# A change to a kernel

A Trainium2 kernel in Tile. Each change is traced through the code before it is run; then its result is given, and at the end why.

## The inputs

From the reference program:

~~~python
D_MODEL = 1024
BATCH = 1
SEQ = 128
DEPTH = 2
DEC_BATCH = 1
DEC_SEQ = 256
PAST_LEN = 128
GRID_W = 64
H_A = 8
KV_A = 2
HD_A = 64
H_B = 8
NOPE_B = 64
ROPE_B = 32
VD_B = 64
KV_RANK = 256
D_RNN = 1024
RNN_BLOCKS = 8
RNN_BS = D_RNN // RNN_BLOCKS
RNN_CONV = 4
RNN_PAD = (2, 1)
RG_C = 8.0
D_FF = 2816
FFN_CONV = 3
FFN_PAD = (1, 1)
N_BRANCH = 3
Q_BLOCK = 128
ROPE_THETA = 10000.0
EPS = 1e-6
QA_W = H_A * HD_A
KA_W = KV_A * HD_A
QB_W = H_B * (NOPE_B + ROPE_B)
IN_SECTIONS = (QA_W, KA_W, KA_W, QB_W, KV_RANK, ROPE_B, D_RNN, D_RNN, N_BRANCH * D_MODEL)
IN_SPLITS = tuple(sum(IN_SECTIONS[:i + 1]) for i in range(len(IN_SECTIONS) - 1))
IN_WIDTH = sum(IN_SECTIONS)
kernel_name = 'hybrid_flow_gqa_mla_rglru_convffn_step'
~~~

The reference program's inputs, by name, type and shape:

~~~text
x_prompt: float32 [1, 128, 1024]
x_sample: float32 [1, 256, 1024]
c: float32 [1, 1024]
cache_gqa_k: float32 [1, 2, 128, 2, 64]
cache_gqa_v: float32 [1, 2, 128, 2, 64]
cache_mla_ckv: float32 [1, 2, 128, 256]
cache_mla_krope: float32 [1, 2, 128, 32]
state_rglru_fwd: float32 [1, 2, 1024]
state_rglru_bwd: float32 [1, 2, 1024]
c_ctx: float32 [1024]
w_ada: float32 [2, 1024, 6144]
b_ada: float32 [2, 6144]
g_pre_mix: float32 [2, 1024]
g_post_mix: float32 [2, 1024]
g_pre_ffn: float32 [2, 1024]
g_post_ffn: float32 [2, 1024]
w_in: float32 [2, 1024, 6944]
g_qa: float32 [2, 64]
g_ka: float32 [2, 64]
g_ckv: float32 [2, 256]
w_uk: float32 [2, 256, 512]
w_uv: float32 [2, 256, 512]
conv_rnn_w: float32 [2, 4, 1024]
conv_rnn_b: float32 [2, 1024]
w_rg: float32 [2, 2, 8, 128, 128]
b_rg: float32 [2, 2, 1024]
w_ig: float32 [2, 2, 8, 128, 128]
b_ig: float32 [2, 2, 1024]
lam: float32 [2, 2, 1024]
w_oa: float32 [2, 512, 1024]
w_ob: float32 [2, 512, 1024]
w_oc: float32 [2, 1024, 1024]
w_out: float32 [2, 1024, 1024]
w_up: float32 [2, 1024, 5632]
conv_ffn_w: float32 [2, 3, 5632]
conv_ffn_b: float32 [2, 5632]
w_down: float32 [2, 2816, 1024]
~~~

## The kernel

This version passes the check below. Parts that the changes do not touch are left out, as marked.

~~~python
import contextlib
import heapq
import concourse.bass as bass
import concourse.tile as tile
from concourse import mybir
F32 = mybir.dt.float32
F32R = mybir.dt.float32r
I32 = mybir.dt.int32
AF = mybir.ActivationFunctionType
ALU = mybir.AluOpType
AX = mybir.AxisListType
D = 1024
KD = D // 128
DEPTH = 2
# ... lines 15 to 17 left out
TOK = (0, 130, 258)
# ... lines 19 to 23 left out
NRAW, NW = 4, 4
NPEND = {"out": 8, "dn": 4}
BUDGET = {"kva": 2.5, "qa": 2.5, "xr": 2.0, "yr": 2.4, "wg": 1.2, "glw": 2.4, "ckr": 3.0, "qb": 3.0}
EVENTS = {"oc": 2, "qb": 1, "gl": 1, "oa": 1, "uk": 1}
C_QA, C_KA, C_VA, C_QB, C_CKV, C_KR, C_XR, C_YR, C_GL = 0, 512, 640, 768, 1536, 1792, 1824, 2848, 3872
MCOLS = (("gpm", 8), ("gpf", 8), ("bsh1", 8), ("bsc1", 8), ("bsh2", 8), ("bsc2", 8))
PCOLS = (("crw", 32), ("crb", 8), ("brg", 16), ("big", 16), ("st", 16), ("cfw", 132), ("cfb", 44))
def _offsets(cols):
    off, o = {}, 0
    for n, w in cols:
        off[n] = o
        o += w
# ... lines 36 to 48 stand in the diff
    for i, it in enumerate(items):
        out.append(it)
        while k < len(extra) and (k + 1) * n <= (i + 1) * len(extra):
            out.append(extra[k])
# ... lines 53 to 66 stand in the diff
        w1 += [("xr", l, a), ("xr", l, b), ("yr", l, a), ("yr", l, b),
               ("gl", l, 2, a), ("wg", l, a), ("gl", l, 2, b), ("wg", l, b)]
    s += fill(w1, ada(l, "gt1", "m2a") if l == 0 else [])
    s += [("ckr", l, k) for k in range(4)]
    s += [("qb", l, 0, k) for k in range(4)]
    s += [("oc", l, m) for m in range(KD)]
    s += [("uv", l), ("uk", l, 0)]
    am = []
    for m in range(KD):
        am += [("gl", l, 0, m), ("oa", l, m)]
    for i, it in enumerate(am):
# ... lines 78 to 83 left out
    for m in range(KD):
        bm += [("gl", l, 1, m), ("ob", l, m)]
    s += fill(bm, ada(l, "m2b"))
    s += [("out", l, k) for k in range(KD)]
    s += ada(l, "gt2") + [("norm2", l)]
# ... lines 89 to 91 left out
    s += fill(up, ada(l + 1, "m1a", "m1b", "gt1") if more else [])
    s += [("dn", l, k) for k in range(KF)]
    s += (ada(l + 1, "m2a") if more else []) + [("norm1", l + 1)]
# ... lines 95 to 99 left out
    return s
NO_UNIT = ("norm1", "norm2")
def units_of(items):
    offs, o = [], 0
    for it in items:
        if it[0] in NO_UNIT:
            continue
        offs.append((it, o))
# ... lines 108 to 114 stand in the diff
    TABLES = {AF.Exp: "e", AF.Tanh: "t", AF.Sigmoid: "s", AF.Sqrt: "q", AF.Gelu_apprx_tanh: "g"}
    TABLE, SWEEPS = 1283, 12
    def __init__(self):
        self.ops, self.mem, self.turns, self.bank, self.main, self.joined = [], {}, {}, {}, False, None
        self.table = self.last = None
    def engine(self, name, e):
        plan = self
        class Proxy:
            def __getattr__(self, method):
                f = getattr(e, method)
                return lambda *args, **kw: plan.add(name, method, f, args, kw)
# ... lines 126 to 148 left out
    def cost(self, eng, method, kw, outs, ins):
        n = self.size(outs[0])
        aps = sum(isinstance(kw.get(k), bass.AP) for k in ("scale", "bias", "scalar", "scalar1", "scalar2", "initial"))
        psum = any(a.space == bass.MemoryType.PSUM for a in outs + ins)
        if eng == "PE":
# ... lines 154 to 158 left out
        if eng == "ACT":
            return 0.833 * n + (50 if psum else 94) + 94 * aps + (95 if "accum_out" in kw else 0)
        if eng == "POOL":
# ... lines 162 to 166 left out
    def add(self, eng, method, f, args, kw):
        outs = [kw[k] for k in ("out", "accum_out") if kw.get(k) is not None]
# ... lines 169 to 173 left out
        if op is not None and op.calls:
            assert op.eng == eng
            op.calls.append((f, args, kw))
            op.dur += self.cost(eng, method, kw, outs, ins)
            self.depend(op, outs, ins)
            return
        if op is None:
            op = Op()
        op.i, op.eng, op.calls, op.after, op.before = len(self.ops), eng, [(f, args, kw)], [], {}
        op.dma, op.main = method == "dma_start", self.main
        op.dur = 4.0 * self.size(outs[0]) * 128 / self.DMA_RATE if op.dma else self.cost(eng, method, kw, outs, ins)
        op.slow = eng == "ACT" and any(isinstance(kw.get(k), bass.AP) for k in ("scale", "bias"))
        self.ops.append(op)
# ... lines 187 to 195 left out
    def behind(self, op, i, wait):
        if i != op.i:
            if i not in op.before:
                self.ops[i].after.append(op.i)
            op.before[i] = wait or op.before.get(i, False)
    def depend(self, op, outs, ins):
        before = {}
        for write, aps in ((False, ins), (True, outs)):
            for ap in aps:
                self.touch(op.i, ap, write, before)
                if ap.space == bass.MemoryType.PSUM:
                    for b in {g // 512 for r in self.spans(ap)[0] for g in r}:
                        turns = self.turns.get(b, [])
                        before.update({i: True for i, e in turns if e != op.eng})
                        self.turns[b] = [t for t in turns if t[1] == op.eng] + [(op.i, op.eng)]
        for i in before:
            self.behind(op, i, True)
        if op.eng == "PE":
# ... lines 214 to 218 left out
    def join(self):
        self.joined = Op()
        self.joined.calls = None
        yield
        self.joined = None
    def touch(self, me, ap, write, before):
        runs, p0, p1 = self.spans(ap)
        mem = self.mem.setdefault(ap.tensor.name, {})
        for a, b in runs:
            for g in range(a // self.GRAIN, b // self.GRAIN + 1):
                ga, gb = max(a, g * self.GRAIN), min(b, g * self.GRAIN + self.GRAIN - 1)
                keep = []
                for e in mem.get(g, ()):
                    o, w, x, y, q0, q1 = e
                    if (write or w) and x <= gb and ga <= y and q0 < p1 and p0 < q1:
                        before[o] = True
                        if write and ga <= x and y <= gb and p0 <= q0 and q1 <= p1:
# ... lines 236 to 239 left out
    def lag(self, p, s):
        if p.dma:
            return self.DMA_LAT
        if not s.before[p.i] or p.eng == s.eng == "PE":
            return 0
        return 275 if s.eng == "PE" else 200 if p.eng == "PE" else 200 if s.slow else 135
    def sweep(self, rank, back):
        ops = self.ops
        free, future, ready = {}, {}, {}
        for op in ops:
            op.left, op.at = len(op.after if back else op.before), 0.0
            if op.eng not in free:
                free[op.eng], future[op.eng], ready[op.eng] = 0.0, [], []
            if not op.left:
                heapq.heappush(future[op.eng], (0.0, op.i))
        start, todo = [0.0] * len(ops), len(ops)
        while todo:
# ... lines 257 to 260 left out
            op = ops[heapq.heappop(ready[e])[1]]
            start[op.i] = t
            free[e] = t + op.dur
            for i in (op.before if back else op.after):
                s = ops[i]
                s.at = max(s.at, free[e] + (self.lag(s, op) if back else self.lag(op, s)))
                s.left -= 1
                if not s.left:
                    heapq.heappush(future[s.eng], (s.at, i))
            todo -= 1
        end = max(free.values())
        return [end - start[op.i] - op.dur for op in ops] if back else start, end
    def order(self):
        ops = self.ops
        now, rank = 0.0, [None] * len(ops)
        for op in ops:
            if op.eng == "PE":
                if True:
                    rank[op.i] = now
                now += op.dur
        for op in reversed(ops):
            late = now if rank[op.i] is None else rank[op.i]
            for i in op.after:
                late = min(late, rank[i] - op.dur - self.lag(op, ops[i]))
            rank[op.i] = late
# ... lines 286 to 295 stand in the diff
            f(*args, **kw)
    def emit(self):
        for op in self.order():
            self.issue(op)
def trunk(tc, I, O, depth=DEPTH):
    nc = tc.nc
    with tc.tile_pool(name="sb", bufs=1) as sb, tc.tile_pool(name="ps", bufs=1, space=bass.MemoryType.PSUM) as pp:
        def t(name, shape, dtype=F32):
            return sb.tile([128] + shape, dtype, name=name)
        B = dict(
            PS=pp.tile([128, 8, 512], F32, name="PS"),
            FA=t("FA", [13344]), RA=t("RA", [19040], F32R), HH=t("HH", [KD, NT], F32R), HL=t("HL", [KD, NT], F32R),
            RAW=t("RAW", [NRAW, WIDTH]), WH=t("WH", [NW, WIDTH], F32R), WL=t("WL", [NW, WIDTH], F32R),
            PARM=t("PARM", [DEPTH, NMOD]), PAR=t("PAR", [NPAR]), GV=t("GV", [384]), CST=t("CST", [512]),
            CS=t("CS", [KD, 32]), MOD=t("MOD", [DEPTH, 4, 2, KD]), GEV=t("GEV", [256]), RG=t("RG", [2, DEPTH * 16]),
            NST=t("NST", [16]), SM=t("SM", [256]), XS=tc.dram_tile([3, 128, D], F32, name="x_spill"),
            AS=tc.dram_tile([2 * DEPTH, 128, 256], F32, name="a_spill"))
        plan = Plan()
        _emit(plan, plan.engine("POOL", nc.gpsimd), plan.engine("DVE", nc.vector), plan.engine("ACT", nc.scalar),
              plan.engine("PE", nc.tensor), plan.engine("SP", nc.sync), I, O, depth, B)
        with tc.manual_schedule():
            plan.emit()
def _emit(plan, G, V, A, PE, SP, I, O, depth, B):
    PS, FA, RA, HH, HL, RAW, WH, WL = (B[k] for k in ("PS", "FA", "RA", "HH", "HL", "RAW", "WH", "WL"))
    PARM, PAR, GV, CST, CS, MOD, GEV, RG, NST, SM, XS, AS = (
        B[k] for k in ("PARM", "PAR", "GV", "CST", "CS", "MOD", "GEV", "RG", "NST", "SM", "XS", "AS"))
# ... lines 322 to 332 left out
    def fa(o, *shape):
        return view(FA, o, shape)
# ... lines 335 to 338 left out
    OCH, OCL = ra(0, KD, NT), ra(3088, KD, NT)
    OAH, OAL = ra(6176, 4, NT), ra(7720, 4, NT)
    OBH, OBL = ra(9264, 4, NT), ra(10808, 4, NT)
# ... lines 342 to 351 left out
    P = fa(0, 896)
    PT = [fa(896 + 896 * i, 896) for i in range(3)]
    TG = [fa(3584, NT), fa(3970, NT)]
    TMP = fa(4356, NT)
    T3 = [[[fa(386 * (6 * i + 3 * d + q), NT) for q in range(3)] for d in range(2)] for i in range(2)]
    ACC = fa(4742, KD, NT)
    SCR = [fa(7830, 512), fa(8342, 512)]
    QA = fa(8854, 3, 512)
    VA = fa(10390, 4, 128)
    VB = fa(8854, 4, 512)
    KA = fa(10902, 3, 128)
    CKC = fa(11286, 128)
    U = [fa(11414, NT), fa(11800, NT)]
    YG = [fa(o, NT) for o in (12186, 12572, 7830, 8216)]
    KRT = fa(7830, 512)
    CKS = fa(8342, 2, 128)
    RT = fa(8598, 128)
    CKV = fa(10902, 3, 256)
    KR = fa(11670, 3, 32)
    QB = fa(11766, 3, 384)
    EV = fa(12958, 256)
    X = fa(0, 3, D)
    JUNK = fa(3072, 512)
# ... lines 375 to 383 stand in the diff
    PR = fa(7058, NT)
    LAM = fa(11414, DEPTH * 16)
    IDN = CST[:, 0:128]
    TAB_A = CST[:, 128:384].rearrange("p (t s d) -> p t s d", t=2, s=2)
    TAB_B = CST[:, 384:512].rearrange("p (t s d) -> p t s d", t=2, s=2)
    def par(name, i):
        o = POFF[name] + i
        return PAR[:, o:o + 1]
    SMN = 248
    HALF = SM[:, SMN:SMN + 8]
    smo = [0]
    def small(n):
        if smo[0] + n > SMN:
# ... lines 397 to 400 left out
    def split(hi, lo, src):
        A.activation(out=hi, in_=src, func=AF.Copy)
        V.tensor_tensor(out=lo, in0=src, in1=f(hi), op=ALU.subtract)
# ... lines 404 to 407 left out
    def rsq_many(v, n):
        y, xh, t = small(n), small(n), small(n)
        V.tensor_scalar(out=y.bitcast(I32), in0=v.bitcast(I32), scalar1=-0.5, scalar2=float(0x5F3759DF),
                        op0=ALU.mult, op1=ALU.add)
        V.tensor_scalar(out=xh, in0=v, scalar1=-0.5, scalar2=None, op0=ALU.mult)
        for _ in range(3):
            V.tensor_tensor(out=t, in0=y, in1=y, op=ALU.mult)
            V.tensor_tensor(out=t, in0=t, in1=xh, op=ALU.mult)
            V.scalar_tensor_tensor(out=y, in0=t, scalar=1.5, in1=y, op0=ALU.add, op1=ALU.mult)
        return y
    items = all_items(depth)
    units, _ = units_of(items)
    nu = len(units)
    where = {}
    for n, it in enumerate(items):
        where[it] = n
    uidx = {u: i for i, (u, _) in enumerate(units)}
    spare = {}
    for l in range(depth):
        for k, o in enumerate((6176, 12352, 14400, 8224, 10272)):
            spare[uidx["out", l, k]] = (o, where["ob", l, 1 + 2 * k if k < 3 else KD - 1])
        spare[uidx["dn", l, KF - 4]] = (16984, where["dn", l, KF - 8])
    order = [i for i, (u, _) in enumerate(units) if u[0] != "ada" and i not in spare]
    sidx = {i: j for j, i in enumerate(order)}
    def freed(i):
        u = units[i][0]
        n = {"out": KD, "dn": KF}.get(u[0])
        if n and u[2] >= n - NPEND[u[0]]:
            u = (u[0], u[1], n - 1)
        return where[u]
    need, soon = [], 0
    begin, later = {}, {}
    for i, (u, _) in enumerate(units):
        if u in FIRST:
            begin[i] = fa(FIRST[u], WIDTH)
        elif u[0] == "ada" and u[2:] in LATER and (u[1] or u[2] == "gt2"):
            begin[i] = fa(LATER[u[2:]], WIDTH)
# ... lines 445 to 451 stand in the diff
        else:
            need.append((where[u] - 2, i))
    dorder = [i for _, i in sorted(need)]
    dpos = {i: d for d, i in enumerate(dorder)}
    sorder = [i for i in dorder if i in sidx or i in spare]
    ring = {"dma": 0, "split": 0, "used": 0, "sdone": 0, "item": -1}
    done, ready = [False] * nu, [False] * nu
    def place(i):
# ... lines 460 to 462 left out
        return WH[:, sidx[i] % NW], WL[:, sidx[i] % NW]
    def raw(i):
        return RAW[:, dpos[i] % NRAW]
    def fetch(i, dst):
        u, off = units[i]
        w = unit_width(u)
        SP.dma_start(out=dst[:, 0:w], in_=I["wstream"][off:off + 128 * w].rearrange("(p w) -> p w", p=128))
    def feed():
        moved = True
        while moved:
            moved = False
            d = ring["dma"]
            if d < len(dorder) and (d < NRAW or done[dorder[d - NRAW]]):
                fetch(dorder[d], RAW[:, d % NRAW])
                ring["dma"] += 1
                moved = True
            j = ring["split"]
            if j < len(sorder) and dpos[sorder[j]] < ring["dma"]:
                i = sorder[j]
                if ring["item"] >= spare[i][1] if i in spare else sidx[i] < ring["sdone"] + NW:
                    w = unit_width(units[i][0])
                    wh, wl = place(i)
                    split(wh[:, 0:w], wl[:, 0:w], raw(i)[:, 0:w])
                    done[i] = ready[i] = True
                    ring["split"] += 1
                    moved = True
    def take():
# ... lines 490 to 496 left out
        assert dpos[i] < ring["dma"]
# ... lines 498 to 510 left out
    def mm3(out, lh, ll, rh, rl, start, stop):
        with plan.join():
            PE.matmul(out, lhsT=lh, rhs=rh, start=start, stop=False)
            PE.matmul(out, lhsT=lh, rhs=rl, start=False, stop=False)
            PE.matmul(out, lhsT=ll, rhs=rh, start=False, stop=stop)
    def fm(out, wh, wl, xh, xl, nk):
        wh = wh[:, 0:nk * 128].rearrange("p (k m) -> p k m", k=nk)
        wl = wl[:, 0:nk * 128].rearrange("p (k m) -> p k m", k=nk)
        plan.main = True
        for k in range(nk):
            mm3(out, wh[:, k], wl[:, k], xh[:, k], xl[:, k], k == 0, k == nk - 1)
        plan.main = False
    def tm(outs, wh, wl, k, w0, n, xh, xl, start, stop, tiles=(0, 1, 2)):
        plan.main = True
        for t in tiles:
            c0 = TOK[t]
            mm3(outs[t], xh[:, k, c0:c0 + 128], xl[:, k, c0:c0 + 128], wh[:, w0:w0 + n], wl[:, w0:w0 + n], start, stop)
        plan.main = False
    def start_constants():
        SP.dma_start(out=X[:, 0], in_=I["x0"][:, 0])
        A.dma_start(out=CS[:, :, 0:2], in_=I["cc"])
        SP.dma_start(out=X[:, 1], in_=I["x0"][:, 1])
        SP.dma_start(out=X[:, 2], in_=I["x0"][:, 2])
        A.dma_start(out=CST, in_=I["cst"])
        A.dma_start(out=PARM, in_=I["parm"])
        SP.dma_start(out=LAM, in_=I["lam"])
        V.memset(CS[:, :, 2:32], 0.0)
        V.memset(HALF, -0.5)
        V.memset(f(HH[:, :, 128:130]), 0.0)
        V.memset(f(HL[:, :, 128:130]), 0.0)
        sg = small(16).rearrange("p (k i) -> p k i", k=KD)
        A.activation(out=sg, in_=CS[:, :, 0:2], func=AF.Tanh, scale=0.5)
        V.scalar_tensor_tensor(out=sg, in0=sg, scalar=1.0, in1=CS[:, :, 0:2], op0=ALU.add, op1=ALU.mult)
        V.tensor_scalar(out=CS[:, :, 0:2], in0=sg, scalar1=0.5, scalar2=None, op0=ALU.mult)
        for n in ("gpm", "gpf"):
            g = PARM[:, :, MOFF[n]:MOFF[n] + 8]
            V.tensor_scalar(out=g, in0=g, scalar1=32.0, scalar2=None, op0=ALU.mult)
    def rnn_constants():
        n = DEPTH * 16
        lam = LAM
        x, k, z, s, s2, q = (fa(11414 + n * (1 + i), n) for i in range(6))
        V.tensor_scalar(out=x, in0=lam, scalar1=-1.0, scalar2=None, op0=ALU.mult)
        V.tensor_tensor(out=x, in0=x, in1=lam, op=ALU.min)
        V.tensor_scalar(out=x, in0=x, scalar1=-87.0, scalar2=None, op0=ALU.max)
        V.tensor_scalar(out=s.bitcast(I32), in0=x, scalar1=-1.4426950408889634, scalar2=None, op0=ALU.mult)
        V.tensor_copy(k, s.bitcast(I32))
        V.scalar_tensor_tensor(out=x, in0=k, scalar=0.693359375, in1=x, op0=ALU.mult, op1=ALU.add)
        V.scalar_tensor_tensor(out=x, in0=k, scalar=-2.12194440e-4, in1=x, op0=ALU.mult, op1=ALU.add)
        fact = [1.0]
        for n in range(1, 11):
            fact.append(fact[-1] * n)
        V.tensor_scalar(out=z, in0=x, scalar1=1.0 / fact[10], scalar2=1.0 / fact[9], op0=ALU.mult, op1=ALU.add)
        for n in range(8, -1, -1):
            V.tensor_tensor(out=z, in0=z, in1=x, op=ALU.mult)
            V.tensor_scalar(out=z, in0=z, scalar1=1.0 / fact[n], scalar2=None, op0=ALU.add)
        V.tensor_scalar(out=s.bitcast(I32), in0=k, scalar1=-8388608.0, scalar2=127.0 * 8388608.0, op0=ALU.mult, op1=ALU.add)
        V.tensor_tensor(out=z, in0=z, in1=s, op=ALU.mult)
        V.tensor_scalar(out=s, in0=z, scalar1=2.0, scalar2=None, op0=ALU.add)
        V.reciprocal(out=s, in_=s)
        V.tensor_tensor(out=s, in0=s, in1=z, op=ALU.mult)
        V.tensor_tensor(out=s2, in0=s, in1=s, op=ALU.mult)
        V.tensor_scalar(out=q, in0=s2, scalar1=1.0 / 17, scalar2=1.0 / 15, op0=ALU.mult, op1=ALU.add)
        for n in (13, 11, 9, 7, 5, 3, 1):
            V.tensor_tensor(out=q, in0=q, in1=s2, op=ALU.mult)
            V.tensor_scalar(out=q, in0=q, scalar1=1.0 / n, scalar2=None, op0=ALU.add)
        V.tensor_tensor(out=q, in0=q, in1=s, op=ALU.mult)
        V.tensor_scalar(out=x, in0=lam, scalar1=0.0, scalar2=None, op0=ALU.min)
        V.scalar_tensor_tensor(out=x, in0=q, scalar=-2.0, in1=x, op0=ALU.mult, op1=ALU.add)
        V.tensor_scalar(out=RG[:, 0], in0=x, scalar1=-4.0, scalar2=None, op0=ALU.mult)
        V.tensor_scalar(out=RG[:, 1], in0=x, scalar1=8.0, scalar2=None, op0=ALU.mult)
    ada_bank = {"b": 7}
# ... lines 582 to 587 stand in the diff
                          start=k == 0, stop=k == KD - 1)
        if k < KD - 1:
            return
        if part in ("gt1", "gt2"):
            V.tensor_copy(GEV, PS[:, b, 0:256])
            return
        sub, g = int(part[1]) - 1, "ab".index(part[2])
        V.tensor_copy(EV, PS[:, b, 0:256])
        pt = PS[:, b, 256:512]
        for h in range(2):
            PE.transpose(pt[:, 128 * h:128 * h + 128], EV[:, 128 * h:128 * h + 128], IDN)
        for i in range(2):
            src = pt.rearrange("p (h j r) -> p r j h", h=2, j=4)[:, i]
            for c, n in ((0, "bsh%d"), (1, "bsc%d")):
                dst = MOD[:, l, 2 * sub + c, i, 4 * g:4 * g + 4]
                o = MOFF[n % (sub + 1)] + 4 * g
                V.tensor_tensor(out=dst.rearrange("p (j h) -> p j h", h=2), in0=src[:, 2 * c:2 * c + 2],
                                in1=PARM[:, l, o:o + 4].rearrange("p (j h) -> p j h", h=2), op=ALU.add)
                if c:
                    o = MOFF["gpm" if sub == 0 else "gpf"] + 4 * g
                    V.scalar_tensor_tensor(out=dst, in0=dst, scalar=1.0, in1=PARM[:, l, o:o + 4], op0=ALU.add, op1=ALU.mult)
    def alpha_build(l, which):
        r = 2 * l + which
        bg, al = ROW[0][:, 0:512], ROW[0][:, 512:768]
        A.dma_start(out=bg, in_=I["rows"][r])
        V.tensor_tensor(out=al, in0=GEV, in1=bg[:, 0:256], op=ALU.add)
        V.scalar_tensor_tensor(out=al, in0=al, scalar=32.0, in1=bg[:, 256:512], op0=ALU.mult, op1=ALU.mult)
        A.dma_start(out=AS[r], in_=al)
        for i in range(2):
            A.dma_start(out=AL[:, i].rearrange("p (j n) -> p j n", j=4),
# ... lines 618 to 620 left out
    def rstd(ss, eps):
        v = small(1)
        V.tensor_scalar(out=v, in0=ss[:, 0:1], scalar1=ss[:, 1:2], scalar2=D * eps, op0=ALU.add, op1=ALU.add)
        return rsq_few(v, 1)
    def prenorm_stat(t, xn=None):
        xn = XN[t % 2] if xn is None else xn
        ss = small(2)
        for h, x in enumerate(halves(X[:, t])):
            A.activation(out=JUNK, in_=x, func=AF.Square, accum_out=ss[:, h:h + 1])
        rs = rstd(ss, EPS)
        (x0, x1), (n0, n1) = halves(X[:, t]), halves(xn)
        V.tensor_scalar(out=n0, in0=x0, scalar1=rs, scalar2=None, op0=ALU.mult)
        A.activation(out=n1, in_=x1, func=AF.Copy, scale=rs)
    def prenorm_T(t, half, xn=None, b=None):
        if xn is None:
# ... lines 636 to 651 stand in the diff
        c0 = TOK[t]
        split(HH[:, 4 * half:4 * half + 4, c0:c0 + 128], HL[:, 4 * half:4 * half + 4, c0:c0 + 128], tmp)
    def post_half(t, h, ss):
        src = PS[:, 2 * t + h]
        A.activation(out=JUNK, in_=src, func=AF.Square, accum_out=ss[:, h:h + 1])
        V.tensor_tensor(out=halves(ROW[t % 2])[h], in0=src, in1=halves(AL[:, 0 if t == 0 else 1])[h], op=ALU.mult)
    def post_rest(t, ss, factor):
        rs = rstd(ss, factor * EPS)
        for x, p in zip(halves(X[:, t]), halves(ROW[t % 2])):
            V.scalar_tensor_tensor(out=x, in0=p, scalar=rs, in1=x, op0=ALU.mult, op1=ALU.add)
    def rope(src, tmp, heads, dim, tab):
        q = dim // 4
        s4 = src.rearrange("p h (g s d) -> p h g s d", g=2, s=2)
        t4 = tmp.rearrange("p h (g s d) -> p h g s d", g=2, s=2)
# ... lines 666 to 670 left out
        V.tensor_tensor(out=src, in0=src, in1=tab[:, 0].unsqueeze(1).to_broadcast([128, heads, dim]), op=ALU.mult)
        V.tensor_tensor(out=src, in0=src, in1=tmp, op=ALU.add)
    def headnorm(banks, dst, heads, g):
# ... lines 674 to 676 left out
        def stat(t):
            if t == 0:
                st["ss"] = small(n)
            sc = SCR[t % 2][:, 0:w]
            A.activation(out=sc, in_=PS[:, banks[t], 0:w], func=AF.Square)
            V.tensor_reduce(out=st["ss"][:, t * heads:(t + 1) * heads], in_=sc.rearrange("p (h d) -> p h d", h=heads),
                            axis=AX.X, op=ALU.add)
        def rs():
            v = small(n)
            V.tensor_scalar(out=v, in0=st["ss"], scalar1=1.0 / 64, scalar2=EPS, op0=ALU.mult, op1=ALU.add)
            st["rs"] = rsq_many(v, n) if n > 8 else rsq_few(v, n)
        def scale(t):
            d = dst[:, t].rearrange("p (h d) -> p h d", h=heads)
# ... lines 690 to 692 left out
        def rot(t):
            d = dst[:, t].rearrange("p (h d) -> p h d", h=heads)
            rope(d, SCR[t % 2][:, 0:w].rearrange("p (h d) -> p h d", h=heads), heads, 64, TAB_A[:, t - 1])
        c = heads / 8.0
        return ([(0.3 + 0.4 * c, lambda t=t: stat(t)) for t in range(3)] + [(1.2 + c, rs)]
                + [(0.2 + 1.2 * c, lambda t=t: scale(t)) for t in range(3)]
                + [(0.7 + 1.5 * c, lambda t=t: rot(t)) for t in (1, 2)])
    def to_feature(src, rows, dst_h, dst_l, b, cols):
        for t in range(3):
            PE.transpose(PS[0:rows, b, 128 * t:128 * t + 128], src(t), IDN)
        for s0, n, d0 in cols:
            split(dst_h[0:rows, d0:d0 + n], dst_l[0:rows, d0:d0 + n], PS[0:rows, b, s0:s0 + n])
    KEYCOLS = ((0, 128, 0), (128, 256, 256))
    att = {}
    def att_scores(qh, ql, kh, kl, r0, rows, scale):
        r = slice(r0, r0 + rows)
        for o, q, k0, n in ((PS[:, 3, 0:384], 128, 128, 384), (PS[:, 3, 384:512], 0, 0, 128), (PS[:, 4, 0:384], 256, 128, 384)):
            mm3(o, qh[r, q:q + 128], ql[r, q:q + 128], kh[r, k0:k0 + n], kl[r, k0:k0 + n], True, True)
        mx, sm = small(3), small(3)
        V.tensor_reduce(out=mx[:, 0:2], in_=PS[:, 3:5, 0:384], axis=AX.X, op=ALU.max)
        V.tensor_reduce(out=mx[:, 2:3], in_=PS[:, 3, 384:512], axis=AX.X, op=ALU.max)
        V.tensor_scalar(out=mx, in0=mx, scalar1=-scale, scalar2=None, op0=ALU.mult)
        for i, (o, p0, n) in enumerate(((PS[:, 3, 0:384], 0, 384), (PS[:, 4, 0:384], 512, 384), (PS[:, 3, 384:512], 384, 128))):
            A.activation(out=P[:, p0:p0 + n], in_=o, func=AF.Exp, scale=scale, bias=mx[:, i:i + 1], accum_out=sm[:, i:i + 1])
        att["sm"] = sm
    def att_norm():
        rc = small(3)
        V.reciprocal(out=rc, in_=att["sm"])
        for i, (p0, n) in enumerate(((0, 384), (512, 384), (384, 128))):
# ... lines 722 to 729 left out
        A.activation(out=PT[n % 3], in_=flat[:, 0:896], func=AF.Copy)
# ... lines 731 to 741 left out
        for c0, n_ in ((0, 128), (130, 256)):
# ... lines 743 to 772 left out
    def conv_rnn(m, b):
        u = U[m % 2]
        w = [par("crw", 8 * j + m) for j in range(4)]
        A.activation(out=u, in_=PS[:, b, 0:NT], func=AF.Identity, scale=w[2], bias=par("crb", m))
        for d0, s0, n, j in ((2, 0, 384, 0), (1, 0, 385, 1), (0, 1, 385, 3)):
            V.scalar_tensor_tensor(out=u[:, d0:d0 + n], in0=PS[:, b, s0:s0 + n], scalar=w[j], in1=u[:, d0:d0 + n],
                                   op0=ALU.mult, op1=ALU.add)
        split(UH[m % 2], UL[m % 2], u)
    def gates(m, wh, wl):
        for d in range(2):
            for q in range(2):
# ... lines 784 to 786 left out
                A.activation(out=T3[m % 2][d][q], in_=PS[:, b, 0:NT], func=AF.Sigmoid,
                             bias=par("brg" if q == 0 else "big", 8 * d + m))
    def rnn_first(l, m):
        def tanh():
            for d in range(2):
                a, i_, c_ = T3[m % 2][d]
                o = 16 * l + 8 * d + m
                A.activation(out=c_, in_=a, func=AF.Tanh, scale=RG[:, 0, o:o + 1])
                V.tensor_tensor(out=i_, in0=i_, in1=U[m % 2], op=ALU.mult)
        return [(1.2, tanh, ("first", m))]
    def rnn_exp(l, m):
        for d in range(2):
            a = T3[m % 2][d][0]
            o = 16 * l + 8 * d + m
            A.activation(out=a, in_=a, func=AF.Exp, scale=RG[:, 1, o:o + 1])
    def rnn_rest(l, g):
        ms = (2 * g, 2 * g + 1)
        def roots(m):
            for d in range(2):
                A.activation(out=T3[m % 2][d][2], in_=T3[m % 2][d][2], func=AF.Sqrt)
        def scan(m, d):
            a, i_, c_ = T3[m % 2][d]
            V.scalar_tensor_tensor(out=c_, in0=a, scalar=1.0, in1=c_, op0=ALU.add, op1=ALU.mult)
            V.tensor_tensor(out=i_, in0=i_, in1=c_, op=ALU.mult)
            for c0, n, init in ((0, 128, 0.0), (130, 256, par("st", 8 * d + m))):
                x = [ap[:, c0:c0 + n] if d == 0 else ap[:, c0:c0 + n][:, ::-1] for ap in (c_, a, i_)]
                V.tensor_tensor_scan(out=x[0], data0=x[1], data1=x[2], initial=init, op0=ALU.mult, op1=ALU.add)
            V.tensor_copy(NST[:, 8 * d + m:8 * d + m + 1], c_[:, 127:128] if d == 0 else c_[:, 0:1])
        def finish(m):
            hf, hb = T3[m % 2][0][2], T3[m % 2][1][2]
            V.tensor_tensor(out=hf, in0=hf, in1=hb, op=ALU.add)
            V.tensor_tensor(out=hf, in0=hf, in1=YG[m % 4], op=ALU.mult)
            split(OCH[:, m], OCL[:, m], hf)
# ... lines 820 to 824 left out
    def conv_ffn(c, b, y):
        w = [par("cfw", 44 * j + c) for j in range(3)]
        A.activation(out=y, in_=PS[:, b, 0:NT], func=AF.Identity, scale=w[1], bias=par("cfb", c))
        V.scalar_tensor_tensor(out=y[:, 1:NT], in0=PS[:, b, 0:NT - 1], scalar=w[0], in1=y[:, 1:NT], op0=ALU.mult, op1=ALU.add)
        V.scalar_tensor_tensor(out=y[:, 0:NT - 1], in0=PS[:, b, 1:NT], scalar=w[2], in1=y[:, 0:NT - 1], op0=ALU.mult, op1=ALU.add)
# ... lines 830 to 839 left out
            pop()
    def drain_side():
        step(1e9)
    def drain_events():
        while events:
            for e in events.pop(0):
                e()
    def do(it):
# ... lines 848 to 868 stand in the diff
            last_tile(l, 1)
            gbank["list"] = (0, 1, 2, 3, 4, 5)
            ada_bank["b"] = 7
        elif kind == "kva":
            k0 = it[2]
            if k0 == 0:
                SP.dma_start(out=PAR, in_=I["par"][l])
                SP.dma_start(out=GV, in_=I["gv"][l])
                SP.dma_start(out=VA[:, 1], in_=I["cv"][l])
# ... lines 878 to 887 stand in the diff
                def kt():
                    to_feature(lambda t: KA[:, t], 128, KAH, KAL, 6, KEYCOLS)
                    split(KAH[:, 128:256], KAL[:, 128:256], CKC)
                side.append((0.9, va))
                side.extend(headnorm((0, 1, 2), KA, 2, GV[:, 64:128]))
                side.append((1.5, kt))
                side.append((0.0, lambda: SP.dma_start(out=O["nv"][l], in_=VA[:, 0])))
        elif kind == "qa":
            k0 = it[2]
            wh, wl = take()
            for kk in range(2):
                k = 2 * k0 + kk
                tm([PS[:, b] for b in (3, 4, 5)], wh, wl, k, 512 * kk, 512, HH, HL, k == 0, k == KD - 1)
            if k0 == 3:
                gbank["list"] = (0, 1, 2, 6, 3, 4, 5)
                side.extend(headnorm((3, 4, 5), QA, 8, GV[:, 0:64]))
                side.append((0.0, lambda: SP.dma_start(out=O["nk"][l], in_=KA[:, 0]), "hn"))
        elif kind == "xr":
# ... lines 906 to 911 left out
            fm(PS[:, b, 0:NT], wh, wl, HH, HL, KD)
            conv_rnn(it[2], b)
        elif kind == "yr":
# ... lines 915 to 919 left out
            fm(PS[:, b, 0:NT], wh, wl, HH, HL, KD)
            A.activation(out=YG[it[2] % 4], in_=PS[:, b, 0:NT], func=AF.Gelu_apprx_tanh)
# ... lines 922 to 928 left out
        elif kind == "ckr":
            k0 = it[2]
            if k0 == 0:
                gbank["list"] = (0, 1, 2)
                def load():
                    A.dma_start(out=CKS, in_=I["ccT"][l])
                    A.dma_start(out=KRT[64:96, 128:256], in_=I["ckrT"][l])
                side.append((0.0, load))
            wh, wl = take()
            for kk in range(2):
                k = 2 * k0 + kk
                tm([PS[:, b, 0:288] for b in (0, 1, 2)], wh, wl, k, 288 * kk, 288, HH, HL, k == 0, k == KD - 1)
            if k0 == 3:
                st = {}
                def stat():
                    st["ss"] = small(3)
                    for t in range(3):
                        A.activation(out=P[:, 0:256], in_=PS[:, t, 0:256], func=AF.Square, accum_out=st["ss"][:, t:t + 1])
                        A.activation(out=KR[:, t], in_=PS[:, t, 256:288], func=AF.Copy)
                    v = small(3)
                    V.tensor_scalar(out=v, in0=st["ss"], scalar1=1.0 / 256, scalar2=EPS, op0=ALU.mult, op1=ALU.add)
# ... lines 950 to 956 left out
                def ckt(c):
                    to_feature(lambda t: CKV[:, t, 128 * c:128 * c + 128], 128, CKH[:, c], CKL[:, c], 6 + c, KEYCOLS)
                    split(CKH[:, c, 128:256], CKL[:, c, 128:256], CKS[:, c])
                def krt():
                    for t in range(3):
                        PE.transpose(PS[0:32, 6, 128 * t:128 * t + 128], KR[:, t], IDN)
# ... lines 963 to 972 left out
        elif kind == "qb":
            g, k0 = it[2], it[3]
# ... lines 975 to 1018 left out
        elif kind in ("oc", "oa", "ob"):
# ... lines 1020 to 1022 left out
            xh, xl, nk = {"oc": (OCH, OCL, 8), "oa": (OAH, OAL, 4), "ob": (OBH, OBL, 4)}[kind]
# ... lines 1024 to 1028 left out
            dst, tg = (ACC[:, m], ACC[:, m]) if kind == "oc" else (TMP, TG[stt["tgi"] % 2])
# ... lines 1030 to 1036 left out
        elif kind in ("out", "dn"):
# ... lines 1038 to 1044 left out
            if k == n - 1:
                pend = stt["pend"]
                stt["pend"] = []
                nl, sub = (l, 1) if kind == "out" else (l + 1, 0)
                more = kind == "out" or l + 1 < depth
                factor = 4.0 if kind == "out" else 1.0
                if len(pend) > NW:
                    ring_first = pend[KD - 3:] + pend[:KD - 3]
                for t in range(3):
                    ss = small(2)
                    seq = ring_first if len(pend) > NW and t == 2 else pend
                    first, last = (seq[0][0] if len(pend) == n else None), seq[-1][0]
                    if len(pend) > NW and t == 2:
                        for kk, wh, wl in seq[:3]:
                            for hf in range(2):
                                tm({t: PS[:, 2 * t + hf]}, wh, wl, kk, 512 * hf, 512, xh, xl, kk == first, False, (t,))
                        seq = seq[3:]
                    for hf in range(2):
                        for kk, wh, wl in seq:
                            tm({t: PS[:, 2 * t + hf]}, wh, wl, kk, 512 * hf, 512, xh, xl, kk == first, kk == last, (t,))
                        post_half(t, hf, ss)
                    if t and more:
                        for half in range(2):
                            prenorm_T(t - 1, half)
                        for half in range(2):
                            prenorm_evac(nl, sub, t - 1, half)
                    post_rest(t, ss, factor)
                    if kind == "dn":
                        if l + 1 == depth:
                            SP.dma_start(out=O["y"][t], in_=X[:, t])
                        else:
                            A.dma_start(out=XS[t], in_=X[:, t])
# ... lines 1077 to 1079 left out
        elif kind == "gat":
# ... lines 1081 to 1085 left out
            fm(PS[:, b, 0:NT], wh, wl, HH, HL, KD)
            conv_ffn(KF + j, b, GY[j % 2])
            A.activation(out=GE[j % 2], in_=GY[j % 2], func=AF.Gelu_apprx_tanh)
        elif kind == "val":
# ... lines 1090 to 1092 left out
            fm(PS[:, b, 0:NT], wh, wl, HH, HL, KD)
# ... lines 1094 to 1096 left out
            split(ACH[:, j], ACL[:, j], PR)
# ... lines 1098 to 1100 left out
        ring["item"] = where[it]
# ... lines 1102 to 1108 left out
            for _ in range(EVENTS[name]):
                if events:
                    for e in events.pop(0):
                        e()
    def last_tile(l, sub):
        for half in range(2):
            prenorm_T(2, half)
        for half in range(2):
# ... lines 1117 to 1131 stand in the diff
    kind, l = u[0], u[1]
    def cols(w, c, k0, nk):
        return w[128 * k0:128 * (k0 + nk)][:, c].reshape(nk, 128, -1).transpose(1, 0, 2)
    def fmaj(w, c0, nk):
# ... lines 1136 to 1141 stand in the diff
        sub, g = int(u[2][1]) - 1, "ab".index(u[2][2])
# ... lines 1143 to 1149 stand in the diff
        return cols(w, np.r_[C_CKV:C_XR], 2 * u[2], 2)
    if kind == "qb":
        return cols(w, np.r_[C_QB + 384 * u[2]:C_QB + 384 * u[2] + 384], 2 * u[3], 2)
    if kind == "xr":
        return fmaj(w, C_XR + 128 * u[2], 8)
    if kind == "yr":
        return fmaj(w, C_YR + 128 * u[2], 8)
    if kind == "gl":
        return fmaj(w, C_GL + D * u[2] + 128 * u[3], 8)
    if kind == "wg":
        return np.stack([a["w_rg"][l, 0, u[2]], a["w_ig"][l, 0, u[2]], a["w_rg"][l, 1, u[2]], a["w_ig"][l, 1, u[2]]], 1)
    if kind == "uv":
        return cols(a["w_uv"][l], np.r_[0:512], 0, 2)
# ... lines 1163 to 1179 left out
def _tables(np):
    n = np.arange(LAT)
    out = []
    for dim in (64, 32):
        q = dim // 4
        inv = (np.float32(10000.0) ** (-np.arange(q, dtype=np.float32) / np.float32(q))).astype(np.float32)
        ar = (n // GRID_W).astype(np.float32)[:, None] * inv
        ac = (n % GRID_W).astype(np.float32)[:, None] * inv
        cr, sr, cc, sc = np.cos(ar), np.sin(ar), np.cos(ac), np.sin(ac)
        cos = np.concatenate([cr, cr, cc, cc], 1)
        sin = np.concatenate([-sr, sr, -sc, sc], 1)
        t = np.stack([cos, sin], 1).astype(np.float32)
        out.append(t.reshape(2, 128, 2 * dim).transpose(1, 0, 2).reshape(128, 4 * dim))
    return out
def layout(inputs, depth=DEPTH):
    import numpy as np
    a = {k: np.asarray(v) for k, v in inputs.items()}
    units, total = units_of(all_items(depth))
    ws = np.empty((total,), np.float32)
    for u, off in units:
        n = 128 * unit_width(u)
        ws[off:off + n] = np.ascontiguousarray(_pack_unit(np, a, u)).reshape(-1)
    x = np.concatenate([a["x_prompt"][0], a["x_sample"][0]], 0)
    def fcol(v, n):
        return v.reshape(-1, n, 128).transpose(2, 0, 1).reshape(128, -1)
    parm = np.empty((128, DEPTH, NMOD), np.float32)
    par = np.empty((DEPTH, 128, NPAR), np.float32)
    for l in range(DEPTH):
        ba = a["b_ada"][l].reshape(6, D)
        vals = dict(gpm=a["g_pre_mix"][l], gpf=a["g_pre_ffn"][l], bsh1=ba[0], bsc1=ba[1], bsh2=ba[3], bsc2=ba[4],
                    crw=a["conv_rnn_w"][l], crb=a["conv_rnn_b"][l], brg=a["b_rg"][l], big=a["b_ig"][l],
                    st=np.stack([a["state_rglru_fwd"][0, l], a["state_rglru_bwd"][0, l]]),
                    cfw=a["conv_ffn_w"][l], cfb=a["conv_ffn_b"][l])
        for name, w in MCOLS:
            parm[:, l, MOFF[name]:MOFF[name] + w] = fcol(vals[name], 8)
        for name, w in PCOLS:
            par[l, :, POFF[name]:POFF[name] + w] = fcol(vals[name], 44 if name[:2] == "cf" else 8)
    ta, tb = _tables(np)
    gv = np.empty((DEPTH, 128, 384), np.float32)
    for l in range(DEPTH):
        gv[l] = np.concatenate([a["g_qa"][l], a["g_ka"][l], a["g_ckv"][l]])[None]
    rows = np.zeros((DEPTH * 2, 4, 32, 2, 256), np.float32)
    for l in range(DEPTH):
        for w in range(2):
            rows[2 * l + w, :, 0:2, 0] = a["b_ada"][l].reshape(6, 4, 1, 256)[2 + 3 * w]
# ... lines 1225 to 1263 left out
~~~

## The check

Each version is built for the chip and then run in the instruction-level simulator with its race detector on. The run must end, and the outputs must be finite and agree with the reference within bounds. A version can fail by a data race, a semaphore race, a deadlock, NaN or inf, wrong values, a read of memory that it has not written, or a refusal by the build. The simulator fills memory that was never written with NaN and refuses most reads of bytes that still belong to an earlier tile. Tile gives a tile its slot at its first write; tiles of one tag take their slots in the order in which the code first writes them, while other ready work may be reordered; a deadlock over slots is found when the kernel is built.

## Change 1, to the kernel above

~~~diff
--- before.py
+++ after.py
@@ -36,13 +36,14 @@
     return off, o
 MOFF, NMOD = _offsets(MCOLS)
 POFF, NPAR = _offsets(PCOLS)
-B1, B2 = 8, 8
-FIRST = {("ada", 0, "m1a", k): o for k, o in enumerate((3584, 7814, 10390))}
-FIRST.update({("ada", 0, "m1b", k): o for k, o in enumerate((0, 1024, 3584, 2048, 5766, 6790, 7814, 4742))})
+QUARTERS = ("q0", "q1", "q2", "q3")
+FIRST = {("ada", 0, q, k): o for q, places in zip(QUARTERS, (
+    (3584, 7814, 8854, 10390), (0, 1024, 3584, 7814), (8854, 2048, 0, 1024), (3584, 7814, 8854, 2048))) for k, o in enumerate(places)}
 LATER = {(p, k): o for p in ("gt2", "m2a") for k, o in ((0, 3584), (1, 4742))}
-EARLY = (("kva", 0, 0), ("qa", 0, 0), ("qa", 0, 1))
 def unit_width(u):
     kind = u[0]
+    if u[:2] == ("kva", 0):
+        return 512
     return {"kva": 1024, "qa": 1024, "ckr": 576, "qb": 768, "uk": 256, "wg": 512, "oa": 512, "ob": 512}.get(kind, 1024)
 def fill(items, extra):
     out, n, k = [], len(items), 0
@@ -53,14 +54,16 @@
             k += 1
     return out + extra[k:]
 def ada(l, *parts):
-    return [("ada", l, p, k) for p in parts for k in range(KD)]
+    return [("ada", l, p, k) for p in parts for k in range(4 if p in QUARTERS else KD)]
 def layer_items(l):
     more = l + 1 < DEPTH
     s = [("kva", l, k) for k in range(2)] + [("qa", l, k) for k in range(4)]
     if l == 0:
-        b = ada(0, "m1b")
-        s = (ada(0, "m1a") + [("kva", 0, 0)] + b[:B1] + [("qa", 0, 0)] + b[B1:B2] + [("qa", 0, 1)] + b[B2:]
-             + [("norm1", 0), ("kva", 0, 1), ("qa", 0, 2), ("qa", 0, 3)])
+        ada(0, "q0") + [("norm1", 0, 0)]
+        for q in range(1, 4):
+            b = ada(0, QUARTERS[q])
+            s += [("kva", 0, q - 1)] + b[:2] + [("qa", 0, q - 1)] + b[2:] + [("norm1", 0, q)]
+        s += [("kva", 0, 3), ("qa", 0, 3)]
     w1 = []
     for a in range(0, KD, 2):
         b = a + 1
@@ -108,7 +111,7 @@
         o += 128 * unit_width(it)
     return offs, o
 class Op:
-    __slots__ = ("i", "eng", "calls", "dur", "dma", "main", "slow", "before", "after", "at", "left")
+    __slots__ = ("i", "eng", "calls", "dur", "dma", "main", "slow", "before", "after", "at", "left", "start")
 class Plan:
     GRAIN = 128
     DMA_LAT, DMA_RATE = 2000, 360.0
@@ -286,10 +289,12 @@
         best = None
         for n in range(self.SWEEPS):
             start, end = self.sweep(rank, False)
+            print('sweep', n, end)
             if best is None or end < best[0]:
                 best = (end, start)
             rank, _ = self.sweep([-s for s in start], True)
         start = best[1]
+        for op in ops: op.start = start[op.i]
         return sorted(ops, key=lambda op: (start[op.i], op.i))
     def issue(self, op):
         for f, args, kw in op.calls:
@@ -375,9 +380,9 @@
     AL = fa(7830, 2, D)
     ROW = [fa(9878, D), fa(5766, D)]
     XN = [fa(10902, D), fa(6790, D)]
-    HT = [fa(11926, D), fa(4742, D)]
+    HT = fa(11926, D)
     TBANK = ((0, 1), (2, 3), (4, 5))
-    XN0, XT0 = fa(4742, 3, D), fa(8854, 3, 512)
+    XN0 = fa(4742, 3, D)
     VY = [fa(4742 + 386 * i, NT) for i in range(2)]
     GY = [fa(5514 + 386 * i, NT) for i in range(2)]
     GE = [fa(6286 + 386 * i, NT) for i in range(2)]
@@ -445,7 +450,7 @@
             later.setdefault(("out", u[1], 0) if u[2] == "gt2" else ("dn", u[1] - 1, 0), []).append(i)
         elif i in sidx:
             j = sidx[i]
-            soon = max(soon, freed(order[j - NW]) if j >= NW else where[("kva", 0, 0)] - 1 if u in EARLY else where[u] - 1)
+            soon = max(soon, freed(order[j - NW]) if j >= NW else where[u] - 1)
             need.append((soon, i))
         elif i in spare:
             need.append((spare[i][1], i))
@@ -582,6 +587,26 @@
     def ada_unit(l, part, k):
         w, _ = take()
         b = ada_bank["b"]
+        if part in QUARTERS:
+            with plan.join():
+                for kk in range(2 * k, 2 * k + 2):
+                    for j in range(4):
+                        o = 512 * (kk % 2) + 128 * j
+                        PE.matmul(PS[32 * j:32 * j + 32, b, 0:128], lhsT=CS[:, kk, :], rhs=w[:, o:o + 128],
+                                  start=kk == 0, stop=kk == KD - 1)
+            if k == 3:
+                f0 = 2 * QUARTERS.index(part)
+                V.tensor_copy(EV[:, 0:128], PS[:, b, 0:128])
+                PE.transpose(PS[:, b, 128:256], EV[:, 0:128], IDN)
+                src = PS[:, b, 128:256].rearrange("p (c h r) -> p r c h", c=2, h=2)
+                for i in range(2):
+                    for c in range(2):
+                        dst = MOD[:, l, c, i, f0:f0 + 2]
+                        o = MOFF[("bsh1", "bsc1")[c]] + f0
+                        V.tensor_tensor(out=dst, in0=src[:, i, c], in1=PARM[:, l, o:o + 2], op=ALU.add)
+                    o = MOFF["gpm"] + f0
+                    V.scalar_tensor_tensor(out=dst, in0=dst, scalar=1.0, in1=PARM[:, l, o:o + 2], op0=ALU.add, op1=ALU.mult)
+            return
         with plan.join():
             for j in range(4):
                 PE.matmul(PS[32 * j:32 * j + 32, b, 0:256], lhsT=CS[:, k, :], rhs=w[:, 256 * j:256 * j + 256],
@@ -636,16 +661,15 @@
             xn, b = XN[t % 2], TBANK[t][half]
         for k in range(4):
             PE.transpose(PS[:, b, 128 * k:128 * k + 128], xn[:, 512 * half + 128 * k:512 * half + 128 * k + 128], IDN)
-    def prenorm_evac(l, sub, t, half, b=None, act=None):
-        b = TBANK[t][half] if b is None else b
-        act = half == 1 if act is None else act
+    def prenorm_evac(l, sub, t, half):
+        b = TBANK[t][half]
         i = 0 if t == 0 else 1
-        tmp = HT[t % 2 if act and half == 0 else 0][:, 512 * half:512 * half + 512].rearrange("p (k n) -> p k n", k=4)
+        tmp = HT[:, 512 * half:512 * half + 512].rearrange("p (k n) -> p k n", k=4)
         for k in range(4):
             sc = MOD[:, l, 2 * sub + 1, i, 4 * half + k:4 * half + k + 1]
             sh = MOD[:, l, 2 * sub, i, 4 * half + k:4 * half + k + 1]
             src = PS[:, b, 128 * k:128 * k + 128]
-            if not act:
+            if half == 0:
                 V.tensor_scalar(out=tmp[:, k], in0=src, scalar1=sc, scalar2=sh, op0=ALU.mult, op1=ALU.add)
             else:
                 A.activation(out=tmp[:, k], in_=src, func=AF.Identity, scale=sc, bias=sh)
@@ -848,21 +872,24 @@
         kind, l = it[0], it[1]
         if kind == "ada":
             ada_unit(l, it[2], it[3])
-            if it[2] == "m1a" and l == 0 and it[3] == KD - 1:
-                for t in range(3):
-                    prenorm_evac(0, 0, t, 0, 3 + t, t == 1)
+            if it[2] in QUARTERS[:3] and it[3] == 3:
+                q = QUARTERS[QUARTERS.index(it[2]) + 1]
                 for i in begin:
-                    if units[i][0][2] == "m1b":
+                    if units[i][0][2] == q:
                         fetch(i, begin[i])
         elif kind == "norm1":
             if l == 0:
+                f0 = 2 * it[2]
                 for t in range(3):
-                    i = 0 if t == 0 else 1
-                    tmp = XT0[:, t].rearrange("p (k n) -> p k n", k=4)
-                    for k in range(4):
-                        V.tensor_scalar(out=tmp[:, k], in0=tmp[:, k], scalar1=MOD[:, 0, 1, i, 4 + k:5 + k],
-                                        scalar2=MOD[:, 0, 0, i, 4 + k:5 + k], op0=ALU.mult, op1=ALU.add)
-                    split(HH[:, 4:8, TOK[t]:TOK[t] + 128], HL[:, 4:8, TOK[t]:TOK[t] + 128], tmp)
+                    i, c0 = 0 if t == 0 else 1, TOK[t]
+                    tmp = XN0[:, t, 128 * f0:128 * f0 + 256].rearrange("p (k n) -> p k n", k=2)
+                    for k in range(2):
+                        sc, sh = (MOD[:, 0, c, i, f0 + k:f0 + k + 1] for c in (1, 0))
+                        if t == 1:
+                            A.activation(out=tmp[:, k], in_=tmp[:, k], func=AF.Identity, scale=sc, bias=sh)
+                        else:
+                            V.tensor_scalar(out=tmp[:, k], in0=tmp[:, k], scalar1=sc, scalar2=sh, op0=ALU.mult, op1=ALU.add)
+                    split(HH[:, f0:f0 + 2, c0:c0 + 128], HL[:, f0:f0 + 2, c0:c0 + 128], tmp)
             elif l < depth:
                 last_tile(l, 0)
         elif kind == "norm2":
@@ -878,10 +905,11 @@
                 SP.dma_start(out=CKC, in_=I["ckT"][l])
                 ada_bank["b"] = 7
             wh, wl = take()
-            for kk in range(4):
-                k = 4 * k0 + kk
+            nk = unit_width(it) // 256
+            for kk in range(nk):
+                k = nk * k0 + kk
                 tm([PS[:, b, 0:256] for b in (0, 1, 2)], wh, wl, k, 256 * kk, 256, HH, HL, k == 0, k == KD - 1)
-            if k0 == 1:
+            if k == KD - 1:
                 def va():
                     for t, kt in ((0, 0), (1, 2), (2, 3)):
                         A.activation(out=VA[:, kt], in_=PS[:, t, 128:256], func=AF.Copy)
@@ -1117,15 +1145,16 @@
             prenorm_evac(l, sub, 2, half)
     start_constants()
     for i in begin:
-        if units[i][0][2] == "m1a":
+        if units[i][0][2] == "q0":
             fetch(i, begin[i])
     feed()
     rnn_constants()
     for t in range(3):
         prenorm_stat(t, XN0[:, t])
-        prenorm_T(t, 1, XN0[:, t], t)
-        A.activation(out=XT0[:, t], in_=PS[:, t], func=AF.Copy)
-        prenorm_T(t, 0, XN0[:, t], 3 + t)
+        for half in range(2):
+            prenorm_T(t, half, XN0[:, t], 2 * t + half)
+        for half in range(2):
+            A.activation(out=XN0[:, t, 512 * half:512 * half + 512], in_=PS[:, 2 * t + half], func=AF.Copy)
     for it in items:
         do(it)
 def _pack_unit(np, a, u):
@@ -1136,6 +1165,9 @@
         return w[:, c0:c0 + 128].reshape(nk, 128, 128).transpose(1, 0, 2)
     pair = np.concatenate([np.r_[64 * p:64 * p + 64, 64 * (p + 4):64 * (p + 4) + 64] for p in range(4)])
     if kind == "ada":
+        if u[2] in QUARTERS:
+            r = a["w_ada"][l, 256 * u[3]:256 * u[3] + 256].reshape(2, 128, 6, 4, D // 4).transpose(1, 0, 2, 3, 4)
+            return r[:, :, 0:2, QUARTERS.index(u[2])]
         r = a["w_ada"][l, 128 * u[3]:128 * u[3] + 128].reshape(128, 6, 2, D // 2)
         if u[2][0] == "g":
             return r[:, 3 * int(u[2][2]) - 1]
@@ -1143,7 +1175,8 @@
         return r[:, 3 * sub:3 * sub + 2, g]
     w = a["w_in"][l]
     if kind == "kva":
-        return cols(w, np.r_[C_KA:C_QB], 4 * u[2], 4)
+        nk = unit_width(u) // 256
+        return cols(w, np.r_[C_KA:C_QB], nk * u[2], nk)
     if kind == "qa":
         return cols(w, C_QA + pair, 2 * u[2], 2)
     if kind == "ckr":
~~~

### Trace

1. The hunks in order.
 - `FIRST` is rebuilt for parts q0 to q3 with FA places; `B1`, `B2` and `EARLY` go. `unit_width` of layer 0's kva becomes 512.
 - `ada` gives 4 units per quarter, and `layer_items(0)` is rewritten.
 - `Op` gains `start`, written in `order`; a print is added to the sweep.
 - `HT` becomes one buffer and `XT0` goes.
 - `soon` loses its `EARLY` case.
 - `ada_unit` gains a quarter branch: PSUM bank `b`, EV, MOD.
 - `prenorm_evac` loses two arguments.
 - The ada and norm1 branches of `do` change: fetches chain from quarter to quarter, and HH/HL are written by pairs of k.
 - In layer 0, kva takes two k per unit.
 - The prologue copies transposes back to XN0 through banks 0 to 5.
 - `_pack_unit` packs quarters and narrower kva units.

2. `layer_items(0)` by hand. The first line leaves `s = [kva 0, kva 1, qa 0, qa 1, qa 2, qa 3]`. In the `if l == 0` block the old code assigned `s = (ada(0, "m1a") + ...`. The new line is `ada(0, "q0") + [("norm1", 0, 0)]`, an expression with no target. Its list is built and dropped. The loop then does `s += ...`, so the six items stay in front.
 Items become: 0 kva0, 1 kva1, 2 to 5 qa0 to qa3, 6 kva0 again, 7 and 8 q1 k0 and k1, 9 qa0 again, 10 and 11 q1 k2 and k3, 12 norm1(0,1), 13 kva1 and so on, up to 27 kva3 and 28 qa3. No q0 unit exists and no norm1(0,0).

3. Does Python stop on the duplicates? `units_of` keeps both copies, with separate offsets. `where` is a dict and keeps the last index: kva0 gives 6, kva1 13, qa0 9, qa1 16. For order[0] to order[3] the `soon` values are 5, 12, 12 and 15, and it never falls, so stream units keep their order in `dorder`. `freed(order[0])` is 6, no error. The first `feed` issues eight RAW loads, and four splits have `sidx[i] < ring["sdone"] + NW`. The first kva therefore has `dpos` 0 and a split weight. Most of `take` is left out, so its other tests cannot be read here; the printed assertion `dpos[i] < ring["dma"]` holds for it.

4. What does item 0 read? kva0 runs `tm([PS[:, b, 0:256] for b in (0, 1, 2)], wh, wl, k, ...HH, HL, k == 0, ...)` with nk = 512 // 256 = 2, so k = 0 and 1. For t = 0, `mm3` has lhsT `HH[:, 0, 0:128]`, then `HL[:, 0, 0:128]`.
 Who has written those bytes? The prologue writes HH and HL only by `V.memset(f(HH[:, :, 128:130]), 0.0)` and its HL twin: columns 128 and 129. `prenorm_stat`, `prenorm_T` and the ACT copies write JUNK, XN0, small statistics and banks 0 to 5. The split into HH is in norm1, first at item 12.
 `touch` finds no writer over columns 0 to 127, so nothing holds the matmul back for HH's data. HH is a tile of its own, so no other buffer's bytes stand in. This read meets the simulator's NaN fill.

5. Could the scheduler put norm1's split ahead of that matmul? norm1(0,1) is traced after item 0 and writes `HH[:, 2:4, ...]`, so it is neither the same k nor a dependence of item 0. For k = 0 and 1 the writer would be norm1(0,0), which is absent from the list. A later layer's norm writes these columns, but its write is recorded behind the earlier reads. No schedule supplies the value.

6. The PSUM side. With `start` true at k = 0, the Trainium skill's PSUM page says that first matmul clears the bits and overwrites, so bank 0 columns 0:256 take lhsT.T @ rhs, with a NaN operand in every product. The later k of items 0 and 1 (1 to 3) accumulate onto it. Finite weights do not remove it.

7. Next, the quarter weights. Who fetches q1? The start loop tests `units[i][0][2] == "q0"`, which no unit matches. In `do`, q1 is fetched when q0 k = 3 has run, which never happens. So q1's `w` has no load: places 0 and 1024 hold X's rows from the input, while 3584 and 7814 lie outside X (0 to 3072) and XN0 (4742 to 7814), and no printed layer 0 line before q1 writes them for this use. q1 k = 3 does fetch q2, and q2 fetches q3. This is a second fault, after the first.

8. MOD for f0 = 0 is never written in layer 0, but its only layer 0 mixer reader, norm1(0,0), is gone too. The duplicated qa3 queues `SP.dma_start(out=O["nk"][l], in_=KA[:, 0])` a first time before kva's k = 7 has queued the norm of KA. That is another unwritten or stale read, also later than item 0.

9. Remaining places. In `ada_unit`, four column tiles write 32 partitions each at 32j into one bank with K = 128; these are different column tiles, which the PSUM page allows. EV is 256 wide and 128 are used. `dst` after the inner loop is the c = 1 slice, so the gain goes on the scale, as intended. The rearrangement `(c h r)` fits 2·2·32 = 128. The `HT` change touches only half-separated slices: half 0 uses 0:512 and half 1 uses 512:1024. `start` in `__slots__` permits the assignment. These close, and none feeds the missing columns.

10. Is it G or E? The bytes are never written, but HH is a live tile with its own slot, not another tile's bytes. By the check's account such memory is filled with NaN, and it is only a read of an earlier tile's bytes that is refused. So the symptom should be NaN in the first kva matmul's operand and result.

11. Weighing. The dropped assignment is certain on every schedule and acts on the first main matmuls. The q1 fetch fault and the KA read come later. No race or deadlock is shown by the printed lines. The forecast is a failure by NaN on the way, with an unwritten-read report as the nearest alternative label.

Verdict before the run: it produces NaN or inf (chance of passing: 2 in 100).

### Result

The version read memory that it had not written, or went out of bounds.

~~~text
RuntimeError: Attempt to read data for sbuf tensor FA_62 (id: 6) accessed memory that's uninitialized
~~~

## Trying a fix

Step 2 found the dropped list `ada(0, "q0") + [("norm1", 0, 0)]`. The message's FA, rather than step 4's HH, fits step 7's q1 places 3584 and 7814, never fetched without q0. Assigning the list to `s` restores q0 and norm1(0,0), starts the fetch chain and removes the duplicates.

~~~diff
--- before.py
+++ after.py
@@ -60,5 +60,5 @@
     s = [("kva", l, k) for k in range(2)] + [("qa", l, k) for k in range(4)]
     if l == 0:
-        ada(0, "q0") + [("norm1", 0, 0)]
+        s = ada(0, "q0") + [("norm1", 0, 0)]
         for q in range(1, 4):
             b = ada(0, QUARTERS[q])
~~~

With `s` assigned, q0 is fetched at the start, each quarter fetches the next, and each norm1 writes its pair of k before kva and qa read it. The quarters' FA places miss XN0, and reused places are read before refetch. The order of kva and qa is single again, with `soon` never falling. The remaining risk lies in the left-out `take` and in scheduling, where a hidden fault may yet show. Chance of passing: 87 in 100.

The patched version passed the check.

The run confirms that the one assignment cures the fault at its source (no chip run was made): nothing of the change is undone and no order beyond the intended list is added. It does not tell which FA read stopped the failing run: "fits step 7's q1 places" is one reading, and step 8's early read of `KA = fa(10902, 3, 128)` lies in FA as well.

## Why change 1 failed

By the check's rule, a read of memory that the version has not written is a failure. A plan derives its order from recorded accesses, so an item that is absent from `items` leaves no write to wait for. Before the change `s = (ada(0, "m1a") + ...` replaced the generic list.

On a chip (not run) the code settles harm: q1's weights are never loaded and HH's k = 0 and 1 are not normalised for layer 0's mixer.

The trace in hindsight. The forecast of NaN did not match: the run stopped on an uninitialized read, which step 11 kept only as the nearest alternative, though step 2 found the true root. Step 10 is false: "it is only a read of an earlier tile's bytes that is refused"; the message refuses uninitialized data. Step 4's "This read meets the simulator's NaN fill" and step 6's "with a NaN operand in every product" fall with it.

Step 7's "This is a second fault, after the first" is wrong twice: the missing fetch follows from the same dropped list, and its place in time rests on trace order, as do step 8's "also later than item 0" and step 11's "The q1 fetch fault and the KA read come later". The plan issues by `start`, so such reads can come before the first kva matmul. The message names FA and not HH, so an FA read was met first.

To carry over. When a work list is rebuilt, check that each new expression is assigned, then follow what its missing items would have triggered: fetches, norms and queued stores. Where a planner reorders by readiness, do not take trace order as the order of failure.
